# A change to a kernel

A Trainium2 kernel in raw Bass. Each change is traced through the code before it is run; then its result is given, and at the end why.

## The inputs

From the reference program:

~~~python
D_MODEL = 1024
BATCH = 1
SEQ = 256
DEPTH = 2
N_HEADS = 16
HEAD_DIM = D_MODEL // N_HEADS
N_KV_GROUPS = 4
HEADS_PER_GROUP = N_HEADS // N_KV_GROUPS
N_BRANCH = 3
CMP_LEN = 32
CMP_STRIDE = 16
CMP_HIDDEN = 4 * HEAD_DIM
SLC_LEN = 64
SLC_TOP_N = 16
WINDOW = 512
Q_BLOCK = 64
D_FF = 2816
CONV_WIDTH = 3
RMS_EPS = 1e-6
NEG_INF = -1e30
FORCE_SCORE = 1e30
GRID_W = 64
CTX_LEN = 256
N_MIXERS = 3
Q_BLOCK_2 = 128
ROPE_BASE = 10000.0
NORM_EPS = 1e-6
DIFF_DH = 64
DIFF_HEADS = D_MODEL // (2 * DIFF_DH)
GQA_DH = 128
GQA_HEADS = D_MODEL // GQA_DH
GQA_KV_HEADS = max(GQA_HEADS // 4, 1)
GQA_GROUP = GQA_HEADS // GQA_KV_HEADS
GLA_HEADS = 4
GLA_DK = D_MODEL // 2
GLA_DV = D_MODEL
GLA_DK_H = GLA_DK // GLA_HEADS
GLA_DV_H = GLA_DV // GLA_HEADS
GLA_GATE_RANK = 16
GLA_TAU = 16.0
GLA_CHUNK = 64
FFN_HIDDEN = ((8 * D_MODEL // 3 + 255) // 256) * 256
N_A = len(range(0, DEPTH, N_MIXERS))
N_B = len(range(1, DEPTH, N_MIXERS))
N_C = len(range(2, DEPTH, N_MIXERS))
def setup_inputs(seed=0):
    out = dict(first_inputs(seed))
    for name, value in second_inputs(seed + 1).items():
        if name != "x":
            out[name + "_2"] = value
    return out
def setup_inputs(seed=0):
    import zlib
    import numpy as np
    out = dict(_drawn_inputs(seed))
    spreads = {}
    factors = {'ada_b': 2.814,
     'kv_norm_g': 3.07,
     'kv_ada_b': 8.0,
     'cmp_pos': 3.199,
     'ada_b_2': 5.0,
     'norm1_g_2': 8.0,
     'norm2_g_2': 8.0,
     'diff_q_norm_2': 8.0,
     'diff_k_norm_2': 8.0,
     'diff_lambda_q1_2': 64.0,
     'diff_lambda_k1_2': 64.0,
     'diff_lambda_q2_2': 8.0,
     'diff_lambda_k2_2': 8.0,
     'diff_subln_2': 8.0,
     'gqa_q_norm_2': 8.0,
     'gqa_k_norm_2': 8.0}
    for name, (base, spread) in spreads.items():
        noise = np.random.default_rng([zlib.crc32(name.encode()), seed]).standard_normal(out[name].shape)
        drawn = base * np.exp(spread * noise) if base else spread * noise
        out[name] = jnp.asarray(drawn.astype(out[name].dtype))
    for name, factor in factors.items():
        out[name] = (out[name] * factor).astype(out[name].dtype)
    return out
~~~

## The kernel

This version passes the check below. Parts that the changes do not touch are left out, as marked.

~~~python
from contextlib import ExitStack, contextmanager
import concourse.bass as bass
import numpy as np
from concourse import mybir
F32 = mybir.dt.float32
F32R = mybir.dt.float32r
ALU = mybir.AluOpType
ACT = mybir.ActivationFunctionType
AX_X = mybir.AxisListType.X
P = 128
D = 1024
KC = D // P
SEQ = 256
FF = 2816
FC = FF // P
UNIT = 2048
WCOL = UNIT // KC
RING = 3
ADA_RING = 2
EPS = 1e-6
DH = 64
HEADS = 16
GROUPS = 4
R = HEADS // GROUPS
CMP_LEN, CMP_STRIDE = 32, 16
N_CMP = (SEQ - CMP_LEN) // CMP_STRIDE + 1
NB = GROUPS * N_CMP
# ... lines 28 to 32 left out
VEC_UNITS = 4
# ... lines 34 to 42 left out
    def done(self, ins, sem, label=None, by=1):
# ... lines 44 to 48 left out
    def at(self, label):
        return 1 if self.known is None else self.known[label]
def trace(nc, t, io, out, stop):
    ctx = ExitStack()
    with ctx:
        def sb(name, shape, dt=F32):
            return ctx.enter_context(nc.sbuf_tensor(name, shape, dt))
        def sem(name):
            return ctx.enter_context(nc.semaphore(name))
        stage = sb("stage", [P, RING, UNIT])
        w_hi = sb("w_hi", [P, RING, UNIT], F32R)
        w_lo = sb("w_lo", [P, RING, UNIT], F32R)
        ada = sb("ada", [P, ADA_RING, UNIT])
        xs = sb("xs", [P, 4, D])
        h_hi = sb("h_hi", [P, KC * 512], F32R)
        h_lo = sb("h_lo", [P, KC * 512], F32R)
        mid = sb("mid", [P, FC * 512])
        silu_t = sb("silu_t", [P, 2, 512])
        gate_b = sb("gate_b", [P, 2, D])
        diag = sb("diag", [P, 2, 512])
        ident = sb("ident", [P, P])
# ... lines 70 to 77 left out
        w2 = sb("w2", [P, 4, DH])
        gsig = sb("gsig", [P, 2, 48])
        astat = sb("astat", [P, 2, 8, 4])
        bank_all = ctx.enter_context(nc.psum_tensor("bank", [P, 8, 512], F32))
        bank = [bank_all[:, i, :] for i in range(8)]
        norm_s = sb("norm_s", [P, 8, 8])
        q_scale = sb("q_scale", [P, KC])
        w_landed = [sem(f"w_landed{i}") for i in range(RING)]
        ada_landed = [sem(f"ada_landed{i}") for i in range(ADA_RING)]
        hi_done = sem("hi_done")
        lo_done = sem("lo_done")
        w_used = sem("w_used")
        first_landed = [sem(f"first_landed{n}") for n in range(FIRST)]
        cmp_landed = sem("cmp_landed")
        ada_used = sem("ada_used")
        ada_rowed = sem("ada_rowed")
        ada_sum = sem("ada_sum")
        ada_col = sem("ada_col")
        acc_s = sem("acc_s")
# ... lines 97 to 102 stand in the diff
        rows_landed = sem("rows_landed")
        cond_landed = sem("cond_landed")
        x_landed = sem("x_landed")
        late_landed = sem("late_landed")
        tables_landed = sem("tables_landed")
        lam_landed = sem("lam_landed")
        pe_s = sem("pe_s")
        dve_s = sem("dve_s")
        act_s = sem("act_s")
        pool_s = sem("pool_s")
# ... lines 113 to 170 left out
        def ada_src(p):
# ... lines 172 to 176 left out
            if v < 20:
                return io["ada_w"][1], v - 11
# ... lines 179 to 191 stand in the diff
            N["vec"] += nvec + (s["pv"] is not None)
            N["chunk"] += 2 * steps if kind in ("ffn", "conv") else 0
# ... lines 194 to 200 stand in the diff
        half, one = 0.5, 1.0
        add("ffn", io["ffn_w_in"][0, 0], io["ffn_w_out"][0, 0], 256, 5, 0, norm_col(0, 0, 0), norm_col(0, 0, 1), half, 11, 2, 11)
        add("conv", io["a_w_in"][0], io["a_w_out"][0], 256, 2, 3, norm_col(0, 1, 0), norm_col(0, 1, 1), one, 4, 3, 4)
# ... lines 204 to 224 left out
        subs = subs[:stop]
# ... lines 226 to 233 left out
        def for_steps(eng, s, f):
            f(0, None)
            with eng.Fori(1, 3) as i:
                f(0, i)
# ... lines 238 to 270 left out
        def after_kv(s):
            return s["n"] > 0 and subs[s["n"] - 1]["kind"] == "kv"
# ... lines 273 to 324 left out
        def d_max(J, m_=slice(0, 2)):
# ... lines 326 to 360 left out
        def groups(s, tt):
            return ((0, 4), (4, 4)) if tt == 0 and not s["A"] else ((0, 1), (1, 1), (2, 2), (4, 2), (6, 2))
        def group_of(s, k, tt):
            return max(k0 for k0, n in groups(s, tt) if k0 <= k)
# ... lines 365 to 377 left out
        def h_at(buf, s, k, tt, n=1):
# ... lines 379 to 386 left out
        def early_half(s):
            return s is not None and s["kind"] == "diff"
        def dve_lo(s):
            return s["T"] == 256 and not s["A"]
        def tight(s):
            return s["n"] > 0 and s["T"] == 256 and not s["A"]
        def early_upd(prev):
# ... lines 394 to 405 stand in the diff
            return f"s{s['n']}", "lo", k // 4 * 4, tt
        KEEP = FC * 256
        at = [KEEP]
# ... lines 409 to 415 left out
        kcT = keep(NB)
# ... lines 417 to 423 left out
        gT = hx2.rearrange("p (h n) -> p h n", h=2)
# ... lines 425 to 474 left out
        def _(sp):
            def load_unit(u, src, k, i=None, per=0, n=None):
                s = u % RING
# ... lines 478 to 484 stand in the diff
                    s = n % ADA_RING
                    if v == subs[7]["v"] and i is None:
                        sp.wait_ge(pe_s, t.at(("ada", "free")))
                    if n < FIRST + ADA_RING and i is None:
                        sp.wait_ge(*ring_free(n - FIRST))
                    else:
                        back = ring_free(n - ADA_RING + (0 if i is None else VEC_UNITS))
                        per = 8 if back[0] is acc_s else VEC_UNITS
                        sp.wait_ge(back[0], back[1] if i is None else back[1] - per + i * per)
                    c0 = j * D if i is None else i * D + j * D
                    a = src[q * 2 * P:(q + 1) * 2 * P, bass.ds(c0, D)].rearrange("(k p) n -> p k n", p=P)
# ... lines 496 to 501 stand in the diff
            sp.dma_start(xs[:, 0:2, :], io["x"][0].rearrange("(t p) d -> p t d", p=P)).then_inc(x_landed, 16)
            for n in range(FIRST):
                src, j = ada_src(n // VEC_UNITS)
                q = n % VEC_UNITS
                a = src[q * 2 * P:(q + 1) * 2 * P, j * D:(j + 1) * D].rearrange("(k p) n -> p k n", p=P)
                sp.dma_start(ada_first[n].rearrange("p (k n) -> p k n", k=2), a).then_inc(first_landed[n], 16)
# ... lines 508 to 514 stand in the diff
                sp.wait_ge(dve_s, t.at((f"s{prev['n']}", "x", 1, 1)))
                sp.wait_ge(pe_s, t.at((f"s{prev['n']}", "gate", 0, 1)))
                sp.wait_ge(ada_sum, rv(prev["v"] + prev["nvec"] - 1) + 1)
                sp.wait_ge(act_s, t.at((f"s{s['n']}", "xss", 1, 1)))
                for q in range(2):
                    for kv in range(2):
                        for dst, c, sem_ in cmp_places(q, kv):
                            src = io["cmp_w1"][kv][q * D + c.start * P:q * D + c.stop * P, :].rearrange("(c p) h -> p c h", p=P)
# ... lines 523 to 548 left out
            for s in subs:
                u = s["u"]
                if s["kind"] == "ffn":
                    first = ada_src(s["v"])
                    later = ada_src(s["v"] + 1) if s["nvec"] > 1 else (None, 0)
                    def block3(k0, i):
# ... lines 555 to 564 stand in the diff
                            if k in k_vec and has_vec(s, i):
                                src, j0 = first if i is None else (later[0], later[1] - 1)
# ... lines 567 to 574 stand in the diff
                elif s["kind"] == "conv":
                    sp.dma_start(w2[:, :, :], io["cmp_w2"].rearrange("k (h p) d -> p (k h) d", p=P)).then_inc(late_landed, 16)
                    sp.dma_start(xs[:, 2:4, :], io["ctx_2"][0].rearrange("(t p) d -> p t d", p=P)).then_inc(late_landed, 16)
# ... lines 578 to 659 left out
                t.done(g.tensor_tensor(dst, h32_pair(k), hi, ALU.subtract), pool_s, (tag, "lo", k, c))
# ... lines 661 to 678 left out
        def _(act):
            a = nc.scalar
            def split(n, i=None, per=0):
                if i is None and n >= n_units:
# ... lines 683 to 689 stand in the diff
            def mid_split(s, j, i=None, first=False):
                T = s["Td"]
                o = s["slots"]
                slot = j % RING
# ... lines 694 to 757 left out
            def affine(s, k):
                tag = f"s{s['n']}"
                act.wait_ge(pe_s, t.at((tag, "tr", 0, k // 4)))
                t.done(a.activation(h32(s, k, 0), xt(s, 0, k), ACT.Identity, scale=modc[:, s["A"], k:k + 1],
                                    bias=modv[:, mv(s, 0), k:k + 1]), act_s, (tag, "h32", k, 0))
            def hi(s, k0, n, tt):
                tag = f"s{s['n']}"
                act.wait_ge(act_s if on_act(s, k0, tt) else dve_s, t.at((tag, "h32", k0 + n - 1, tt)))
                t.done(a.copy(h_group(h_hi, s, k0, n, tt), h32_group(s, k0, n, tt)), act_s, (tag, "hi", k0, tt))
            def hi_turned(s, k0, n):
                tag = f"s{s['n']}"
                act.wait_ge(pe_s, t.at((tag, "tr", 1, 0)))
                for k in range(k0, k0 + n):
                    ins = a.activation(h_at(h_hi, s, k, 1), xt(s, 1, k), ACT.Identity, scale=modc[:, s["A"], k:k + 1],
                                       bias=modv[:, mv(s, 0), k:k + 1])
                t.done(ins, act_s, (tag, "hi", k0, 1))
# ... lines 774 to 794 left out
            def boundary(prev, s):
# ... lines 796 to 831 left out
                for tt in range(n_prev):
                    y_stats(prev, tt)
                    if tt == n_prev - 1 and s["T"] == 512:
                        act.wait_ge(w_used, nu)
                        for k in s["ks"][6:]:
                            hi_pair(s, k, s["cs"][0])
# ... lines 838 to 846 stand in the diff
                    for k0, n in groups(s, 1):
                        if k0 < 4:
# ... lines 849 to 865 left out
            def gate(s, tag, c):
                for h in range(2):
                    act.wait_ge(pe_s, t.at((tag, "gate", c, h)))
                    t.done(a.copy(gate_b[:, c, h * 512:(h + 1) * 512], gate_bank(s, h, c)[:, :]), act_s, (tag, "gateb", c, h))
# ... lines 870 to 890 left out
            def cmp_act(j):
                if j == 0:
                    act.wait_ge(dve_s, t.at("cmp_gin"))
                    t.done(a.activation(hx2, hx3, ACT.Tanh, scale=GELU_SCALE), act_s, "cmp_tanh")
                elif j == 1:
                    act.wait_ge(pe_s, t.at("cmp_turned"))
                    t.done(a.copy(gT, bank[5][:, 0:256].rearrange("p (h n) -> p h n", h=2)), act_s, "cmp_gT")
# ... lines 898 to 904 stand in the diff
                act.wait_ge(dve_s, t.at("q_scale"))
# ... lines 906 to 1097 left out
            for si, s in enumerate(subs):
                tag = f"s{si}"
                if s["A"] == 0:
                    boundary(subs[si - 1] if si else None, s)
                if s["kind"] == "ffn":
# ... lines 1103 to 1109 stand in the diff
                        ci = 0 if i is None else i * 6
                        for q in range(2):
                            if q == 0:
                                act.wait_ge(part_done[0], s["sb"][0] + j + 1 + (0 if i is None else i * 3))
                            else:
                                act.wait_ge(w_used, u + 2 * j + 1 + ci)
                            if c + 2 * j + q >= 2 or i is not None:
# ... lines 1117 to 1128 stand in the diff
                        for q in range(3):
                            split(u + 3 * j + q + 2)
# ... lines 1131 to 1138 left out
                if s["kind"] in ("ffn", "conv"):
                    for k in range(s["Td"] // 256):
                        gate(s, tag, k)
                    if T == 512:
                        mid_split(s, 0)
# ... lines 1144 to 1149 stand in the diff
                        gate(s, tag, 0)
                    if j == 1 and i is None and early_half(nxt):
                        first_half(s, nxt)
                    if j == s["bsteps"] - 1 and i is None and early_half(nxt):
                        act.wait_ge(w_used, s["u"] + s["units"] + j - 1)
                        hi_pair(nxt, nxt["ks"][5], nxt["cs"][0])
                nxt = subs[si + 1] if si + 1 < len(subs) else None
# ... lines 1157 to 1160 left out
        def _(dve):
            v = nc.vector
            def split(n, i=None, per=0):
                if i is None and n >= n_units:
                    return
                s = n % RING
                dve.wait_ge(hi_done, n + 1 + (0 if i is None else i * per))
                v.tensor_tensor(w_lo[:, s, :], stage[:, s, :], w_hi[:, s, :].bitcast(F32), ALU.subtract).then_inc(lo_done, 1)
            def mid_split(s, j, i=None):
                T = s["Td"]
                o = s["slots"]
                slot = j % RING
                c = 2 * j * T if i is None else i * (2 * RING * T) + 2 * j * T
                r = slice(o + slot * 2 * T, o + (slot + 1) * 2 * T)
                dve.wait_ge(mhi_done, s["b"] + j + 1 + (0 if i is None else i * RING))
                v.tensor_tensor(h_lo[:, r], mid[:, bass.ds(c, 2 * T)], h_hi[:, r].bitcast(F32), ALU.subtract).then_inc(mlo_done, 1)
# ... lines 1177 to 1185 left out
                t.done(v.tensor_copy(ada_row[:, :], bank[z][:, :]), dve_s, ("half", vi))
# ... lines 1187 to 1254 left out
            def y_update(s, tt):
# ... lines 1256 to 1274 left out
                for h in range(2):
                    x = xs[:, tt, h * 512:(h + 1) * 512]
                    dve.wait_ge(dve_s, t.at((tag, "upd", tt, h)))
                    if s["post"]:
                        t.done(v.scalar_tensor_tensor(out=x, in0=upd(h), scalar=st(0, tt, 4), in1=x, op0=ALU.mult, op1=ALU.add),
# ... lines 1280 to 1291 stand in the diff
                if tight(s):
                    t.done(v.tensor_scalar(xn(tt)[:, 512:1024], xs[:, tt, 512:1024], st(1, tt, 4), None, ALU.mult), dve_s, (tag, "xnb", tt))
            def affine(s, k, tt, src_tag):
                tag = f"s{s['n']}"
                dve.wait_ge(pe_s, t.at((src_tag, "tr", tt, k // 4)))
                if tight(s) and tt == 1 and k < 4:
                    dve.wait_ge(act_s, t.at((tag, "hi", 2, 1)))
                if s["A"]:
                    if tt:
                        dve.wait_ge(pool_s, t.at((tag, "lo", group_of(s, k, 0), 0)))
                    else:
                        dve.wait_ge(pool_s, t.at((src_tag, "lo", group_of(subs[s["n"] - 1], k, 0), 0)))
                        dve.wait_ge(dve_s, t.at(lo_by_dve(subs[s["n"] - 1], k, 1)))
                t.done(v.tensor_scalar(h32(s, k, tt), xt(s, tt, k), modc[:, s["A"], k:k + 1], modv[:, mv(s, 0), k:k + 1], ALU.mult, ALU.add),
                       dve_s, (tag, "h32", k, tt))
            def lo_half(s, k0):
                tag = f"s{s['n']}"
                dve.wait_ge(act_s, t.at((tag, "hi", 6 if k0 else 2, 1)))
                dve.wait_ge(dve_s, t.at((tag, "h32", k0 + 3, 1)))
                t.done(v.tensor_tensor(h_group(h_lo, s, k0, 4, 1), h32_group(s, k0, 4, 1),
                                       h_group(h_hi, s, k0, 4, 1).bitcast(F32), ALU.subtract), dve_s, lo_by_dve(s, k0, 1))
# ... lines 1313 to 1325 left out
                t.done(v.tensor_tensor(dst, h32_pair(k), hi, ALU.subtract), dve_s, (tag, "lo", k, c))
# ... lines 1327 to 1335 left out
            def boundary(prev, s):
# ... lines 1337 to 1367 left out
                else:
# ... lines 1369 to 1374 left out
                    lo_half(s, 0)
                    lo_half(s, 4)
# ... lines 1377 to 1389 stand in the diff
                        lo_half(s, 4)
                        lo_half(s, 0)
                    if s["T"] == 256:
                        split(nu + 1)
            def gate(s, tag, st):
                if st == 0:
                    dve.wait_ge(ada_col, rv(mv(s, 2)) + 1)
                gv = modv[:, mv(s, 2), 8 * st:8 * st + 8]
                if s["post"]:
                    t.done(v.scalar_tensor_tensor(out=modc[:, 2, 8 * st:8 * st + 8], in0=gv, scalar=s["weight"],
                                                  in1=cols[:, s["g_post"]:s["g_post"] + 8], op0=ALU.mult, op1=ALU.mult), dve_s, (tag, "G", st))
# ... lines 1401 to 1652 left out
            for si, s in enumerate(subs):
# ... lines 1654 to 1663 left out
                if s["kind"] == "ffn":
                    def step(j, i=None):
                        split(u + 2 * j + 2, i, 6)
# ... lines 1667 to 1673 stand in the diff
                            dve.wait_ge(silu_done, s["sc"] + 2 * j + q + 1 + k)
                            if q == 0:
                                dve.wait_ge(part_done[1], s["sb"][1] + j + 1 + (0 if i is None else i * 3))
                            else:
                                dve.wait_ge(w_used, u + 2 * j + 2 + k)
                            o = (2 * j + q) * T if i is None else i * (6 * T) + (2 * j + q) * T
                            v.tensor_tensor(mid[:, bass.ds(o, T)], silu_t[:, q, 0:T], bank[up_bank(s, j, i) + 2 + q][:, 0:T], ALU.mult).then_inc(mid_done, 1)
# ... lines 1681 to 1788 left out
        def _(pe):
# ... lines 1790 to 1817 left out
            def acc_sum(vi, z, i=None):
                pe.wait_ge(acc_s, acc_base(vi) + (8 if i is None else i * 8))
                pe.wait_ge(ada_col, rv(vi) + (0 if i is None else i - 1))
                for st in range(streams(vi)):
                    for c in range(KC):
                        if is_late(vi):
                            o = 32 * st + 4 * c
                            ins = m.matmul(bank[z][:, o:o + 4], acc[st][:, c * P:(c + 1) * P], ones[:, 0:4], start=True, stop=True)
                        else:
                            ins = m.transpose(bank[z + 2 * st + c // 4][:, c % 4 * P:(c % 4 + 1) * P], acc[st][:, c * P:(c + 1) * P], ident[:, :])
                ins.then_inc(ada_sum, 1)
# ... lines 1829 to 1876 left out
            def pair_product(s, dst, slot, q, c, first, between=()):
# ... lines 1878 to 1881 left out
                for part in range(2):
                    for k in ks:
# ... lines 1884 to 1892 left out
                        else:
                            if first:
                                pe.wait_ge(lo_s, t.at((tag, "lo", k, c)))
                            ins = m.matmul(out_, wh, h_lo[:, h0:h0 + 256], start=False, stop=(k == ks[-1]))
                    if part == 0:
# ... lines 1898 to 1903 stand in the diff
                    for part in range(2):
                        if c == s["cs"][0]:
                            pe.wait_ge(lo_done, u + part + 1)
                            if part == 1:
                                turn(s, 3)
                        for q in range(2):
                            first = part == 0 and q == 0
# ... lines 1911 to 1914 left out
            def turn(s, tt):
                tag = f"s{s['n']}"
                for h in range(2):
                    pe.wait_ge(*((dve_s if tight(s) else act_s, t.at((tag, "xnb", tt))) if h else (dve_s, t.at((tag, "xn", tt)))))
                    for k in range(4 * h, 4 * h + 4):
                        ins = m.transpose(xt(s, tt, k), xn(tt)[:, k * P:(k + 1) * P], ident[:, :])
                    t.done(ins, pe_s, (tag, "tr", tt, h))
            def gate(s, tag, c):
                if s["post"]:
                    gv = modc[:, 2, 8 * c:8 * c + 8]
                    pe.wait_ge(dve_s, t.at((tag, "G", c)))
                else:
                    gv = modv[:, mv(s, 2), 8 * c:8 * c + 8]
                    pe.wait_ge(ada_col, max(rv(mv(s, 2)), rv(s["v"] + 2) if s["dv"] else 0) + 1)
                for h in range(2):
                    if c:
                        pe.wait_ge(act_s, t.at((tag, "gateb", c - 1, h)))
                    for k in range(4):
                        ins = m.transpose(gate_bank(s, h, c)[:, k * P:(k + 1) * P], gv[:, 4 * h + k:4 * h + k + 1].broadcast_to([P, P]), ident[:, :])
                    t.done(ins, pe_s, (tag, "gate", c, h))
            def down(s, tag, after, after_s):
# ... lines 1936 to 1949 left out
                def products(j, i, tt, kcs=(0, 1), halves=((0, 1),)):
                    slot, ms = (u + j) % RING, j % RING
                    for hs in halves:
                        for kc in kcs:
                            first = i is None and j == 0 and kc == 0
                            last = j == nb - 1 and kc == 1 and i is None
                            r = o + (2 * ms + kc) * T + tt * P
                            passes = ((h_hi, w_hi), (h_hi, w_lo), (h_lo, w_hi))
# ... lines 1958 to 1964 left out
                    return ins
# ... lines 1966 to 1971 stand in the diff
                            pe.wait_ge(mid_done, s["c"] + 2 * nb)
                        if s["kind"] == "conv" and j == 0 and tt == 1:
                            pe.wait_ge(mid_done, s["c"] + 8)
# ... lines 1975 to 1977 left out
                    ins.then_inc(w_used, 1)
# ... lines 1979 to 2090 left out
            def cmp_second():
                pe.wait_ge(act_s, t.at("cmp_gT"))
# ... lines 2093 to 2099 stand in the diff
                        ins = m.matmul(bank[4][0:N_CMP, g * DH:(g + 1) * DH], gT[:, hc, 64 + g * N_CMP:64 + (g + 1) * N_CMP],
                                       w2[:, 2 + hc, :], start=(hc == 0), stop=(hc == 1))
                t.done(ins, pe_s, "cmp_out")
            def nsa_pe(s, tag):
                u, T = s["u"], s["T"]
                for n in range(4):
                    pe.wait_ge(lo_done, u + n + 1)
# ... lines 2107 to 2339 left out
            for si, s in enumerate(subs):
# ... lines 2341 to 2364 left out
                if s["kind"] == "ffn":
                    def block3(j0, i):
                        for j in range(3):
                            first = i is None and j == 0
                            if j < 2 and has_vec(s, i) and not first and not s["dv"]:
                                vec_acc(s["v"], j, i)
                            also = None
                            if after_kv(s) and i is None:
                                kv_tag = f"s{s['n'] - 1}"
                                also = ({(0, 1): (lambda: pe.wait_ge(act_s, t.at((kv_tag, "ev", 5, 0))),)},
                                        {(1, 1): (cmp_turn,)}, {(1, 0): (cmp_second,)})[j]
                            elif s["dv"] and j == 0 and i is not None:
                                also = {(0, 1): (lambda: pe.wait_ge(act_s, t.at("cmp_kept")) if after_kv(s) else None, lambda: acc_sum(s["v"], 4, i))}
                            elif seam_before(s) and i is None and j == 1:
                                also = {(0, 0): (lambda: vec_sum(seam_before(s)[0]),)}
                            elif first and s["nvec"] and not fills(s) and not s["dv"]:
# ... lines 2381 to 2399 stand in the diff
                        pe.wait_ge(ada_col, rv(v0) + 1)
                        gate(s, tag, 0)
# ... lines 2402 to 2418 left out
                if nxt and not second_pairs(nxt):
# ... lines 2420 to 2423 left out
                    if s["late"]:
                        acc_sum(s["v"] + s["late"], pause_bank(nxt))
                    if seam:
# ... lines 2427 to 2433 stand in the diff
         "kv_ada_w", "kv_ada_b", "kv_w", "cmp_pos", "cmp_w1", "cmp_w2", "b_w_in", "b_w_out", "c_2", "ctx_2", "c_ctx_2",
         "ada_w_2", "ada_b_2", "norm1_g_2", "norm2_g_2", "ffn_w_gu_2", "ffn_w_down_2", "diff_w_in_2", "diff_w_out_2",
# ... lines 2436 to 2440 left out
    half = dh // 2
# ... lines 2442 to 2445 left out
def program(nc, shapes, marks):
    io = {n: nc.dram_tensor(f"in_{n}", shapes[n], F32, kind="ExternalInput").ap() for n in NAMES + ["rope64", "rope128"]}
# ... lines 2448 to 2461 left out
~~~

## The check

Each version is built for the chip and then run in the instruction-level simulator with its race detector on. The run must end, and the outputs must be finite and agree with the reference within bounds. A version can fail by a data race, a semaphore race, a deadlock, NaN or inf, wrong values, a read of memory that it has not written, or a refusal by the build. The simulator fills memory that was never written with NaN and refuses most reads of bytes that still belong to an earlier tile.

## Change 1, to the kernel above

~~~diff
--- before.py
+++ after.py
@@ -97,6 +97,8 @@
         acc_red = sem("acc_red")
         part_done = [sem(f"part_done{i}") for i in range(3)]
         silu_done = sem("silu_done")
+        nat_done = sem("nat_done")
+        mid_turned = sem("mid_turned")
         mid_done = sem("mid_done")
         mhi_done = sem("mhi_done")
         mlo_done = sem("mlo_done")
@@ -179,13 +181,17 @@
             return io["ada_w_2"][(v - 20) // 6], (v - 20) % 6
         def norm_col(layer, sub, which):
             return col_at["norm_g"] + ((layer * 3 + sub) * 2 + which) * KC
-        plan = [("prologue",)]
-        N = dict(unit=0, vec=2, chunk=0, bstep=0, silu=0, step=[0, 0, 0])
+        def by_token(s):
+            return s["kind"] == "ffn" and s["T"] == 256
+        loads = []
+        def unit_landed(n):
+            return 16 * sum(loads[n % RING:n + 1:RING])
+        N = dict(unit=0, vec=2, chunk=0, bstep=0, silu=0, nat=0, step=[0, 0, 0])
         def add(kind, w_in, w_out, T, nvec, v0, g_pre, g_post, weight, steps, parts, bsteps, Td=None):
             hb, slots = (2048, 0) if len(subs) in (4, 5, 6) else (0, 0 if (Td or T) == 512 else 2048)
             s = dict(n=len(subs), kind=kind, Td=Td or T, hb=hb, slots=slots, A=1 if len(subs) == 4 else 0, xb=0 if T == 256 and len(subs) not in (3, 4) else 4, cs=(1, 0) if kind == "diff" else (0, 1),
                      ks=[3, 4, 5, 6, 7, 2, 0, 1] if kind == "diff" else list(range(KC)), w_in=w_in, w_out=w_out, T=T, v=N["vec"], nvec=nvec, v0=v0, dv=len(subs) in (0, 1, 2, 4, 6, 8), u=N["unit"], c=N["chunk"],
-                     b=N["bstep"], sc=N["silu"], sb=list(N["step"]), g_pre=g_pre, g_post=g_post, weight=weight,
+                     b=N["bstep"], sc=N["silu"], nat=N["nat"], sb=list(N["step"]), g_pre=g_pre, g_post=g_post, weight=weight,
                      post=g_post is not None, late=4 if nvec == 5 else 1 if kind == "conv" else None, units=steps * parts, bsteps=bsteps,
                      pv=N["vec"] + nvec if len(subs) in (1, 4, 5) else None)
             N["unit"] += steps * parts + bsteps
@@ -194,7 +200,10 @@
             N["bstep"] += bsteps
             if kind == "ffn":
                 N["silu"] += 2 * steps
-            for q in range(parts if kind in ("ffn", "conv") else 0):
+            loads.extend([2 if by_token(s) else 1] * (steps * parts) + [1] * bsteps)
+            if by_token(s):
+                N["nat"] += steps
+            for q in range(1 if by_token(s) else parts if kind in ("ffn", "conv") else 0):
                 N["step"][q] += steps
             subs.append(s)
         subs = []
@@ -394,12 +403,20 @@
             return prev["n"] + 1 < len(subs) and tight(subs[prev["n"] + 1])
         def second_pairs(s):
             return s["T"] == 512 and not early_half(s)
+        def token_bank(s, j, i, tt):
+            if j == 0 and i is None and tt and s["xb"] == 0:
+                return bank[6]
+            return bank[2 * tt + (j in (1, 9))]
+        def turned_bank(j):
+            return bank[1 if j == FC // 2 - 1 else 7]
+        def nat_mid(tt):
+            return silu_t[:, tt, 256:512]
         def up_bank(s, j, i=None):
             return 4 if s["kind"] == "ffn" and s["T"] == 512 and j == 0 and i is None else 0
         def pairs_late(s):
             return s["kind"] == "gqa"
         def on_act(s, k, tt):
-            return tt == 0 and s["T"] == 256 and (s["n"] == 0 or tight(s) and k >= 4)
+            return tt == 0 and s["T"] == 256 and (s["n"] == 0 or tight(s) and (k < 4) == by_token(s))
         def slices(s):
             return [4, 5, 6, 7, 0, 1, 2, 3] if tight(s) else list(range(KC))
         def lo_by_dve(s, k, tt):
@@ -478,7 +495,11 @@
                 if u >= RING or i is not None:
                     sp.wait_ge(lo_done, u - RING + 1 + (0 if i is None else i * per))
                 dst = stage[:, s, 0:k * (n or UNIT // k)].rearrange("p (k n) -> p k n", k=k)
-                sp.dma_start(dst, src).then_inc(w_landed[s], 16)
+                if type(src) is tuple:
+                    for g, half in enumerate(src):
+                        sp.dma_start(dst[:, :, g * WCOL:(g + 1) * WCOL], half).then_inc(w_landed[s], 16)
+                else:
+                    sp.dma_start(dst, src).then_inc(w_landed[s], 16)
             def load_vec(v, src, j, half, i=None):
                 for q in (2 * half, 2 * half + 1):
                     n = ring_at[v, q]
@@ -496,6 +517,9 @@
                     sp.dma_start(ada[:, s, :].rearrange("p (k n) -> p k n", k=2), a).then_inc(ada_landed[s], 16)
             def col_unit(w, c0):
                 return w[:, bass.ds(c0, WCOL)].rearrange("(k p) n -> p k n", p=P)
+            def pair_unit(w, part, c0):
+                rows = w[part * D // 2:(part + 1) * D // 2, :].rearrange("(k p) n -> p k n", p=P)
+                return rows[:, :, bass.ds(c0, WCOL)], rows[:, :, bass.ds(c0 + FF, WCOL)]
             def row_unit(w, r0):
                 return w[bass.ds(r0, 2 * P), :].rearrange("(k p) n -> p k n", p=P)
             t.marks["cond_rows"] = load_rows(sp, pieces[0:3], cond_landed)
@@ -508,7 +532,7 @@
             for k in range(RING):
                 if k == 2:
                     sp.wait_ge(ada_used, 4)
-                load_unit(k, subs[0]["w_in"][:, k % 2 * FF + k // 2 * WCOL:k % 2 * FF + (k // 2 + 1) * WCOL].rearrange("(k p) n -> p k n", p=P), KC)
+                load_unit(k, pair_unit(subs[0]["w_in"], k % 2, k // 2 * WCOL), KC // 2)
             def load_cmp(prev, s):
                 for n in (ring_at[CMP, 0], ring_at[CMP, 1]):
                     sp.wait_ge(*ring_free(n - ADA_RING))
@@ -555,10 +579,13 @@
                         for k in range(3):
                             c0 = k * WCOL if i is None else i * (3 * WCOL) + k * WCOL
                             c1 = FF + k * WCOL if i is None else i * (3 * WCOL) + (FF + k * WCOL)
-                            if i is not None or u + 2 * k >= RING:
-                                load_unit(u + 2 * k, col_unit(s["w_in"], c0), KC, i, 6)
-                            if i is not None or u + 2 * k + 1 >= RING:
-                                load_unit(u + 2 * k + 1, col_unit(s["w_in"], c1), KC, i, 6)
+                            for part in range(2):
+                                if i is None and u + 2 * k + part < RING:
+                                    continue
+                                if by_token(s):
+                                    load_unit(u + 2 * k + part, pair_unit(s["w_in"], part, c0), KC // 2, i, 6)
+                                else:
+                                    load_unit(u + 2 * k + part, col_unit(s["w_in"], c1 if part else c0), KC, i, 6)
                             if k == 0 and i is None and seam_before(s):
                                 load_vec(seam_before(s)[0], *ada_src(seam_before(s)[0]), 1)
                             k_vec = (1, 2) if (after_kv(s) or seam_before(s)) and i is None else (0, 2) if s["dv"] else (0, 1)
@@ -567,8 +594,11 @@
                                 load_vec(s["v"], src, j0, k_vec.index(k), i)
                     for_steps(sp, s, block3)
                     for k in (9, 10):
-                        load_unit(u + 2 * k, col_unit(s["w_in"], k * WCOL), KC)
-                        load_unit(u + 2 * k + 1, col_unit(s["w_in"], FF + k * WCOL), KC)
+                        for part in range(2):
+                            if by_token(s):
+                                load_unit(u + 2 * k + part, pair_unit(s["w_in"], part, k * WCOL), KC // 2)
+                            else:
+                                load_unit(u + 2 * k + part, col_unit(s["w_in"], part * FF + k * WCOL), KC)
                         if s["nvec"] == 5 and k == 9:
                             load_vec(s["v"] + 3, *ada_src(s["v"] + 3), 0)
                     b_units(s, u + 22)
@@ -683,7 +713,7 @@
                     return
                 s = n % RING
                 k = 0 if i is None else i * per
-                act.wait_ge(w_landed[s], 16 * (n // RING + 1) + (0 if i is None else i * (16 * per // RING)))
+                act.wait_ge(w_landed[s], unit_landed(n) + (0 if i is None else i * (16 * per // RING * loads[n])))
                 if n >= RING or i is not None:
                     act.wait_ge(w_used, n - RING + 1 + k)
                 a.copy(w_hi[:, s, :], stage[:, s, :]).then_inc(hi_done, 1)
@@ -838,9 +868,22 @@
                         split(nu + 1)
                     if tight(s) and tt == 1:
                         act.wait_ge(dve_s, t.at((tag, "A", 0)))
-                        for k in range(4, KC):
-                            affine(s, k)
+                        for k in range(KC):
+                            if on_act(s, k, 0):
+                                affine(s, k)
+                        if by_token(s):
+                            hi(s, 0, 4, 0)
                     x_norm(prev, s, tt)
+                if tight(s) and by_token(s):
+                    hi(s, 4, 4, 0)
+                    for k0, n in groups(s, 1):
+                        if k0 == 4:
+                            split(nu + 1)
+                        if k0 < 4:
+                            hi_turned(s, k0, n)
+                        else:
+                            hi(s, k0, n, 1)
+                    return
                 if tight(s):
                     for k0, n in groups(s, 0):
                         hi(s, k0, n, 0)
@@ -898,7 +941,7 @@
                 else:
                     act.wait_ge(pe_s, t.at("cmp_out"))
                     a.mul(kcT[0:64, :], bank[6][0:64, 0:NB], 0.5)
-                    a.mul(kcT[64:128, :], bank[7][64:128, 0:NB], 0.5)
+                    a.mul(kcT[64:128, :], bank[5][64:128, 0:NB], 0.5)
                     t.done(a.mul(vc[0:N_CMP, :], bank[4][0:N_CMP, 0:GROUPS * DH], 0.5), act_s, "cmp_kept")
             def nsa_act(s, tag):
                 u = s["u"]
@@ -1103,7 +1146,31 @@
                     table(ACT.Silu)
                 u, c = s["u"], s["c"]
                 T = s["T"]
-                if s["kind"] == "ffn":
+                def turned_copy(j, i=None):
+                    act.wait_ge(mid_turned, s["nat"] + j + 1 + (0 if i is None else i * 3))
+                    o = 2 * j * T if i is None else i * (6 * T) + 2 * j * T
+                    a.copy(mid[:, bass.ds(o, 2 * T)], turned_bank(j)).then_inc(mid_done, 2)
+                if by_token(s):
+                    def step(j, i=None):
+                        split(u + 2 * j + 2, i, 6)
+                        if j or i is not None:
+                            turned_copy(j - 1, i)
+                        split(u + 2 * j + 3, i, 6)
+                        for tt in range(2):
+                            if tt == 0:
+                                act.wait_ge(part_done[0], s["sb"][0] + j + 1 + (0 if i is None else i * 3))
+                            else:
+                                act.wait_ge(w_used, u + 2 * j + 2 + (0 if i is None else i * 6))
+                            if j or i is not None:
+                                act.wait_ge(nat_done, 2 * (s["nat"] + j - 1) + tt + 1 + (0 if i is None else i * 6))
+                            a.activation(silu_t[:, tt, 0:T], token_bank(s, j, i, tt)[:, 0:T], ACT.Silu).then_inc(silu_done, 1)
+                        if after_kv(s) and i is None and j < 3:
+                            cmp_act(j)
+                    for_steps(act, s, lambda j0, i: [step(j, i) for j in range(3)])
+                    step(9)
+                    mid_split(s, 0)
+                    step(10)
+                elif s["kind"] == "ffn":
                     def step(j, i=None):
                         per = 6
                         split(u + 2 * j + 2, i, per)
@@ -1117,12 +1184,8 @@
                                 act.wait_ge(mid_done, c + 2 * j + q - 1 + ci)
                             a.activation(silu_t[:, q, 0:T], bank[up_bank(s, j, i) + q][:, 0:T], ACT.Silu).then_inc(silu_done, 1)
                         split(u + 2 * j + 3, i, per)
-                        if after_kv(s) and i is None and j < 3:
-                            cmp_act(j)
                     for_steps(act, s, lambda j0, i: [step(j, i) for j in range(3)])
                     step(9)
-                    if T == 256:
-                        mid_split(s, 0)
                     step(10)
                 elif s["kind"] == "conv":
                     for j in range(4):
@@ -1144,6 +1207,8 @@
                 def turn_over(j, i):
                     if i is not None or j + 1 < s["bsteps"]:
                         mid_split(s, j + 1, i)
+                    if by_token(s) and j == 0 and i is None:
+                        turned_copy(FC // 2 - 1)
                     if i is not None or j + AHEAD < s["bsteps"]:
                         split(s["u"] + s["units"] + j + AHEAD, i, RING)
                     if j == 1 and i is None and s["kind"] in ("nsa", "gqa"):
@@ -1280,12 +1345,12 @@
                                dve_s, (tag, "x", tt, h))
                     else:
                         t.done(v.tensor_tensor(x, upd(h), x, ALU.add), dve_s, (tag, "x", tt, h))
-            def x_norm(s, tt, meanwhile=()):
+            def x_norm(s, tt, meanwhile=(), ahead=1):
                 tag = f"s{s['n']}"
-                for f in meanwhile[0:1]:
+                for f in meanwhile[0:ahead]:
                     f()
                 mean(1, tt, (tag, "xss", tt, 0), (tag, "xmean0", tt))
-                for f in meanwhile[1:]:
+                for f in meanwhile[ahead:]:
                     f()
                 inverse(1, tt, (tag, "xroot", tt), (tag, "rstd", tt))
                 t.done(v.tensor_scalar(xn(tt)[:, 0:512], xs[:, tt, 0:512], st(1, tt, 4), None, ALU.mult), dve_s, (tag, "xn", tt))
@@ -1377,13 +1442,21 @@
                     split(nu + 1)
                 for tt in range(n_prev):
                     y_update(prev, tt)
-                    if s["T"] == 256:
+                    if by_token(s) and tt == 1:
+                        x_norm(s, tt, one[4:8], 3)
+                    elif s["T"] == 256:
                         x_norm(s, tt, one[0:4] if tt == 1 else (lambda: None, lambda: upd_second(prev)))
                     else:
                         if tt == 1:
                             split(nu + 1)
                         x_norm(s, tt)
-                if n_prev:
+                if n_prev and by_token(s):
+                    for f in one[8:16]:
+                        f()
+                    lo_half(s, 0)
+                    split(nu + 1)
+                    lo_half(s, 4)
+                elif n_prev:
                     for f in one[8:] if s["T"] == 256 else pair:
                         f()
                     if tight(s):
@@ -1667,7 +1740,17 @@
                         split(u + 2 * j + 3, i, 6)
                         if j == 10 and T == 512:
                             gate(s, tag, 1)
-                        for q in range(2):
+                        for tt in range(2 if by_token(s) else 0):
+                            k = 0 if i is None else i * 6
+                            dve.wait_ge(silu_done, s["sc"] + 2 * j + tt + 1 + k)
+                            if tt == 0:
+                                dve.wait_ge(part_done[0], s["sb"][0] + j + 1 + (0 if i is None else i * 3))
+                            else:
+                                dve.wait_ge(w_used, u + 2 * j + 2 + k)
+                            if j or i is not None:
+                                dve.wait_ge(mid_turned, s["nat"] + j + (0 if i is None else i * 3))
+                            v.tensor_tensor(nat_mid(tt), silu_t[:, tt, 0:T], token_bank(s, j, i, tt)[:, T:2 * T], ALU.mult).then_inc(nat_done, 1)
+                        for q in range(0 if by_token(s) else 2):
                             k = 0 if i is None else i * 6
                             if q and j == 10 and T == 512:
                                 mid_split(s, 0)
@@ -1898,6 +1981,67 @@
                         for f in between:
                             f()
                 return ins
+            def token_product(s, dst, slot, part, tt, passes, first, start, stop):
+                tag, T = f"s{s['n']}", s["T"]
+                for n, (lo_, w_) in enumerate(passes):
+                    for kk in range(KC // 2):
+                        k = 4 * part + kk
+                        if first and lo_ and tt and dve_lo(s):
+                            pe.wait_ge(dve_s, t.at(lo_by_dve(s, k, 1)))
+                        elif first and lo_:
+                            pe.wait_ge(pool_s, t.at((tag, "lo", group_of(s, k, tt), tt)))
+                        elif first:
+                            pe.wait_ge(act_s, t.at((tag, "hi", group_of(s, k, tt), tt)))
+                        r = s["hb"] + k * T + tt * P
+                        for m_, wx in enumerate(w_):
+                            ins = m.matmul(dst[:, :], (h_lo if lo_ else h_hi)[:, r:r + P], wx[:, slot, kk * 2 * WCOL:(kk + 1) * 2 * WCOL],
+                                           start=start and n == 0 and kk == 0 and m_ == 0,
+                                           stop=stop and n == len(passes) - 1 and kk == KC // 2 - 1 and m_ == len(w_) - 1)
+                return ins
+            def turn_mid(s, j, i=None):
+                k = 0 if i is None else i * 3
+                pe.wait_ge(nat_done, 2 * (s["nat"] + j + 1) + 2 * k)
+                if j or i is not None:
+                    pe.wait_ge(mid_done, s["c"] + 2 * j + 2 * k)
+                for c in range(2):
+                    for tt in range(2):
+                        o = (2 * c + tt) * P
+                        ins = m.transpose(turned_bank(j)[:, o:o + P], nat_mid(tt)[:, c * P:(c + 1) * P], ident[:, :])
+                ins.then_inc(mid_turned, 1)
+            def token_step(s, j, i, first, also):
+                u = s["u"]
+                hi_pass, lo_pass = (False, (w_hi, w_lo)), (True, (w_hi,))
+                for part in range(2):
+                    n = u + 2 * j + part
+                    k = 0 if i is None else i * 6
+                    if not (first and part):
+                        pe.wait_ge(lo_done, n + 1 + k)
+                    for tt in range(2):
+                        dst = token_bank(s, j, i, tt)
+                        last = {0: j - 1, 1: j - 3, 2: j - 2, 9: j - 2, 10: j - 2}[j]
+                        if part == 0 and (i is not None or last >= 0):
+                            pe.wait_ge(nat_done, 2 * (s["nat"] + last) + tt + 1 + k)
+                        args = (s, dst, n % RING, part, tt)
+                        if first and part == 0 and tt == 0:
+                            token_product(*args, (hi_pass,), True, True, False)
+                            if tight(s):
+                                turn(s, 1)
+                            ins = token_product(*args, (lo_pass,), True, False, False)
+                        elif first and part and tt == 0:
+                            pe.wait_ge(hi_done, n + 1)
+                            token_product(*args, ((False, (w_hi,)), lo_pass), True, False, False)
+                            pe.wait_ge(lo_done, n + 1)
+                            ins = token_product(*args, ((False, (w_lo,)),), True, False, True)
+                        else:
+                            ins = token_product(*args, (hi_pass, lo_pass), first, part == 0, part == 1)
+                        if tt:
+                            ins.then_inc(w_used, 1)
+                        elif part:
+                            ins.then_inc(part_done[0], 1)
+                        if part == 0 and tt == 0 and (j or i is not None):
+                            turn_mid(s, j - 1, i)
+                        for f in (also or {}).get((part, tt), ()):
+                            f()
             def first_step_pairs(s):
                 u = s["u"]
                 for c in s["cs"]:
@@ -1966,6 +2110,8 @@
                 def step(j, i):
                     ready(j, i)
                     for tt in range(n_tiles):
+                        if by_token(s) and i is None and j == 0 and tt == 1:
+                            turn_mid(s, FC // 2 - 1)
                         if s["kind"] == "diff" and j == 0 and tt == 2:
                             pe.wait_ge(act_s, t.at((tag, "o")))
                         if s["kind"] == "ffn" and T == 512 and i is None and j == 0 and tt == 2:
@@ -2093,7 +2239,7 @@
                 pe.wait_ge(late_landed, 32)
                 for half in range(2):
                     for hc in range(2):
-                        m.matmul(bank[6 + half][64 * half:64 * half + 64, 0:NB], w2[:, hc, :], gT[:, hc, 0:NB],
+                        m.matmul(bank[6 - half][64 * half:64 * half + 64, 0:NB], w2[:, hc, :], gT[:, hc, 0:NB],
                                  start=(hc == 0), stop=(hc == 1), tile_position=(0, 64 * half))
                 for g in range(GROUPS):
                     for hc in range(2):
@@ -2381,19 +2527,24 @@
                                 also = {(0, 0): (lambda: vec_acc(s["v"], 0),)}
                             if first and T == 512:
                                 first_step_pairs(s)
+                            elif by_token(s):
+                                token_step(s, j, i, first, also)
                             else:
                                 up_step(j, i, 2, (0, 2), first, also)
                         if has_vec(s, i) and not s["dv"]:
                             vec_sum(s["v"], i)
                     for_steps(pe, s, block3)
                     also = {}
-                    up_step(9, None, 2, (0, 2), False, {(0, 1): (lambda: acc_sum(s["v"] + 2, 4),)} if s["dv"] else None)
-                    if T == 256:
-                        also[1, 0] = (lambda: gate(s, tag, 0),)
+                    also9 = {(0, 1): (lambda: acc_sum(s["v"] + 2, 4),)} if s["dv"] else None
+                    if by_token(s):
+                        token_step(s, 9, None, False, also9)
+                        also[1, 0] = (lambda: pe.wait_ge(mid_done, c + 20), lambda: gate(s, tag, 0))
+                        token_step(s, 10, None, False, also)
                     else:
+                        up_step(9, None, 2, (0, 2), False, also9)
                         also[0, 1] = (lambda: gate(s, tag, 0),)
                         also[1, 0] = (lambda: gate(s, tag, 1),)
-                    up_step(10, None, 2, (0, 2), False, also)
+                        up_step(10, None, 2, (0, 2), False, also)
                 elif s["kind"] == "conv":
                     v0 = s["v"]
                     def early_gate():
@@ -2427,7 +2578,7 @@
                         vec_acc(seam[0], None, z0=4 if nxt["xb"] == 0 else 3, qs=seam[1][1:2])
                     if fills(nxt):
                         vec_acc(nxt["v"], 0)
-                    if not early_half(nxt):
+                    if not early_half(nxt) and not by_token(nxt):
                         turn(nxt, n_tiles - 1)
     return t
 NAMES = ["x", "c", "ada_w", "ada_b", "norm_g", "ffn_w_in", "ffn_w_out", "a_w_in", "a_conv", "a_w_out", "kv_norm_g",
~~~

### Trace

1. Inventory in diff order.
 - New semaphores `nat_done`, `mid_turned`.
 - New plan: `by_token`, `loads`, `unit_landed`, counter `nat`; `step[0]` alone is counted for token subs.
 - `token_bank` (banks 0 to 3, or 6), `turned_bank` (7, or 1), `nat_mid` in `silu_t[:, tt, 256:512]`; `on_act` halves swapped for ffn.
 - `load_unit` takes a tuple, giving two DMAs on `w_landed[s]`; `pair_unit` cuts K in halves and carries gate and up columns side by side.
 - Act: `split` threshold, boundary order, cmp bank 7 to 5, token `step`, `turned_copy(10)` in `turn_over`.
 - DVE: `x_norm` with `ahead`, the `one` slices, `lo_half` order, token products.
 - PE: `token_product`, `turn_mid`, `token_step`, a turn in `down`, cmp bank, gate placement, and `turn(nxt, ...)` dropped for token subs.

2. Load shapes. `pair_unit(w, part, c0)` takes 512 rows as [128, 4, n] and columns `c0` and `c0 + FF`, 256 each. With k = 4, `dst` is [128, 4, 512], filled at g*256. `token_product` reads `kk * 2 * WCOL`, 512 columns, with `k = 4 * part + kk`. The two agree: the bank holds gate in 0:256 and up in 256:512, and one output fills exactly one 2 KiB bank.

3. Can two DMAs on one semaphore satisfy a wait early? A pair unit adds 32. `unit_landed(n)` sums all units of the slot: n = 0 gives 32, n = 3 gives 64, n = 22 (slot 1) adds 16. In the loop, 16*6//3*2 = 64 per trip is two pair units per slot. Unit n + 3 is issued only after `lo_done` n + 1, which follows the full wait for unit n. Every wait is for the full total, as the Trainium skill's DMA page demands.

4. `w_used` and `part_done`. Each part increments `w_used` after tt = 1, giving u+2j+1 and u+2j+2. `part_done[0]` rises once per step after (1, 0). Act and DVE wait on `s["sb"][0] + j + 1` for tt = 0 and u+2j+2 for tt = 1. `step[0]` grows by 11, matching 11 increments.

5. Bank reuse. tt = 0 uses 0,1,0 per trip, then 1 for step 9 and 0 for step 10. `last` gives j-1 for trip j = 0 (global 3i-1, bank 0), j-3 for j = 1, j-2 for j = 2, 7 for step 9, 8 for step 10. For i = 1, j = 0, tt = 0 the wait is 2*(nat-1)+1+6 = 2*(nat+2)+1, the first product of step 2. The DVE product waits `silu_done`, so both readers are finished. It closes.

6. `silu_t`. Silu of step j overwrites 0:256 after `nat_done` of step j-1 for that tt. `nat_mid` is overwritten after `mid_turned` reaches nat+j, that is `turn_mid(j-1)`. Both WAR hazards are ordered.

7. `turn_mid(j-1)` runs in step j after (0, 0). For j = 0, i = 1: nat_done 2*nat+6 (steps 0 to 2), mid_done c-2+6 = c+4 (copies 0 and 1). `turned_copy(-1, 1)` waits mid_turned nat+3 and writes at 1536-512 = 1024, the columns of step 2. Transposes land at `(2*c+tt)*P`, feature chunk then token, as `mid` is laid out. `mid_done` rises by 2 eleven times, matching `2 * steps` = 22.

8. Is there a cycle? Act step j: `split(u+2j+2)` needs u+2j used; `turned_copy(j-1)` needs PE (0, 0) of step j, whose unit u+2j was split in step j-1; `split(u+2j+3)` needs u+2j+1 used, PE part 0. That part needs `nat_done` of step j-1 at most, and DVE reaches it after `split(u+2j+1)`, itself fed in Act step j-1. Step 10: mid_done c+20 is `turned_copy(9)`, ahead of the step's silu on Act. No cycle.

9. Last turn. `turn_mid(10)` in the down pass, j = 0, tt = 1, uses bank 1, last read by step 9's product; `nat_done` covers it. The printed wait on `c + 2 * nb` at j = 0 sits under `T == 512`, so it does not block T = 256. `turned_copy(10)` follows in `turn_over(0)`. That down products avoid bank 1 is decided by lines left out.

10. Boundary. A tight ffn now does k 0..3 on Act, `hi(s, 0, 4, 0)` waiting `act_s`, and k 4..7 on DVE through `one[4:8]`, `hi(s, 4, 4, 0)` waiting `dve_s` for h32 7. The old use of `one[0:4]` for k below 4 and `one[8:]` for tt = 1 suggests the index; the list itself is left out. DVE's tt = 1 slices below 4 wait for `hi` 2, which Act issues before `split(nu+1)`.

11. Moved `turn(s, 1)`. PE first does the (0, 0) hi pass: it needs `hi` 0 of tt = 0, which Act issues before `x_norm(prev, s, 1)`. The turn then waits `xn` 1, which, of this sub's transposes, depends on `tr` 0 only. Part 1 needs `hi_done` u+2 (Act, before `hi` 4 of tt = 1) and `lo_done` u+2 (DVE, after `lo_half(s, 0)`). No circular wait. In the xb = 0 case tt = 1 goes to bank 6, and its first matmul waits the tt = 1 `hi`, which follows the previous sub's update.

12. The cmp move. Bank 5 is read by `cmp_gT` before `cmp_second` writes it, and `pe.wait_ge(act_s, t.at("cmp_gT"))` closes that. `bank[6 - half]` and the Act read of `bank[5][64:128]` match, leaving bank 7 to `turn_mid`.

13. After kv, does the ("ev", 5, 0) wait at (0, 1) still come early enough? Previously the first two products used banks 0 and 1 before it, with 2 and 3 after. Now a sub with xb = 4 writes bank 2 at (0, 1), before the wait runs. Which bank that eviction reads, and whether the tt = 1 `hi` wait already covers it, is decided by left-out lines. This stays open.

14. Does `acc_sum(vi, 4, i)` reach bank 7? With two streams it writes `z + 2*st + c//4`, up to 7, after `turn_mid` and the tt = 1 product. `streams` is left out, so this is open also.

15. Forecast: every printed count, shape and order closes. The riskiest new access is the reuse of bank 7 across `turn_mid`, closed by `pe.wait_ge(mid_done, s["c"] + 2 * j + 2 * k)`. The residue is a bank conflict after kv or with `acc_sum`, which no printed line shows. A pass is expected, with a data race as the likeliest failure.

Verdict before the run: it passes the check (chance of passing: 62 in 100).

### Result

The version failed with a data race.

~~~text
PsumBankConflict: PSUM bank conflict (core 0): PE WRITE(bank) and the earlier Activation READ(bank) both use PSUM bank 2, partitions 0-31, and nothing orders them: the earlier instruction is Activation instruction #332 and engine PE is only synchronized with Activation instructions through #330.
Prior Instruction I-2482 : ACT TensorCopy wait:S[w_used]>=88 out=[dt.float32@mid_set+8192:[[11264, 128], [1, 512]]] in=[dt.float32@bank_set+1024:[[4096, 128], [1, 512]]]  update:S[act_s]++1
Current Instruction I-12170 :  PE Matmult wait:S[act_s]>=113 out=[dt.float32@bank_set+1024:[[4096, 128], [1, 512]]] in=[dt.float32r@w_hi_set+2048:[[6144, 128], [1, 512]], dt.float32r@h_hi_set+2176:[[4096, 128], [1, 128]]] start_tensor_calc=True stop_tensor_calc=False tile_size=(128, 128) tile_position=(0, 0) 
~~~

## Trying a fix

Step 13 already raised this. Activation #332's bank 2 read is likely the `("ev", 5, 0)` eviction; PE, even with its `act_s` >= 113 met, is synchronized only through #330. `h_hi` offset 2176 = 2048 + 128 identifies the tt = 1 product. The eviction wait must precede that write, hence key (0, 0).

~~~diff
--- before.py
+++ after.py
@@ -2518,5 +2518,5 @@
                             if after_kv(s) and i is None:
                                 kv_tag = f"s{s['n'] - 1}"
-                                also = ({(0, 1): (lambda: pe.wait_ge(act_s, t.at((kv_tag, "ev", 5, 0))),)},
+                                also = ({(0, 0): (lambda: pe.wait_ge(act_s, t.at((kv_tag, "ev", 5, 0))),)},
                                         {(1, 1): (cmp_turn,)}, {(1, 0): (cmp_second,)})[j]
                             elif s["dv"] and j == 0 and i is not None:
~~~

The wait now runs after the bank 0 product and before the first write of bank 2, so the eviction is ordered; banks 1 and 3 come later still. The eviction waits for `w_used` 88, likely the previous sub's last unit, so the earlier wait should close no cycle. The remaining risk is a second fault in code not yet reached, above all bank 5 or 7 around `cmp_second` and `vec_sum`. Chance of passing: 66 in 100.

The patched version passed the check.

The run confirms that the eviction wait at (0, 0) orders the bank 2 read before the write; the patched version was not run on a chip. This cures the fault: the tt = 1 product may no longer start before that eviction, an overlap that was never safe, and no other part of the change is given up. That the read is `("ev", 5, 0)`, and that 88 is the previous sub's last unit, were guesses at left-out kv lines, marked as likely.

## Why change 1 failed

The Trainium skill's PSUM page gives the rule: a TensorE write and a ScalarE read of one bank and quadrant must be ordered. By that page an overlap on a chip raises `PSUM_COLLISION` and the read mostly returns wrong data (not run). Before the change, silu read banks 0 and 1 and DVE read `up_bank + 2 + q`, so banks 2 and 3 were likely filled in part 1, after the (0, 1) wait.

The trace in hindsight. Step 13 reached the right place, "writes bank 2 at (0, 1), before the wait runs", but left it open, and step 15 then declared that "every printed count, shape and order closes". That was false of the order on bank 2, and the access that step 15 called the riskiest, the reuse of bank 7, was not the one that failed. A pass needed the tt = 1 `hi` wait, or another wait ahead of the write, to cover the eviction. Printed lines argued against relying on that: `A` is 1 at sub 4 (the only sub with `hb` 2048 and, at T = 256, `xb` 4), Activation runs `boundary` only `if s["A"] == 0`, and for that sub DVE's `affine` waits on the previous sub's transposes and on `lo` results, not on an eviction. The existing `("ev", 5, 0)` wait, hung after the (0, 1) product, marked what it guarded.

Step 11 examined only the tight case and the `xb` 0 case; step 5 checked reuse inside the sub, not against the previous one.

Step 14's `acc_sum` doubt was not the failure. The patched version keeps that call, and its run raised no objection.

To carry over. When a change alters which PSUM bank each product of a step fills, recheck every wait hung between products by position: it, or another wait, must still precede the first write to the bank whose earlier reader it guards.
